# A change to a kernel

A Trainium2 kernel in Tile for eight cores. Each change is traced through the code before it is run; then its result is given, and at the end why.

## The inputs

From the reference program:

~~~python
D_MODEL = 1024
BATCH = 1
SEQ = 2048
DEPTH = 1
CHUNK = 64
POOL_WIDTH = D_MODEL // 2
POOL_GROUPS = 4
POOL_GROUP_DIM = POOL_WIDTH // POOL_GROUPS
POOL_WINDOWS = (2, 4, 8, 16)
CONV_WIDTH = D_MODEL // 2
CONV_K = 31
D_FF = 4 * D_MODEL
IN_COLS = POOL_WIDTH + 2 * CONV_WIDTH + 2 * D_MODEL
EPS = 1e-6
kernel_name = "hybrid_pool_conformer_conv_gated_block"
_drawn_inputs = setup_float32
def setup_float32(seed: int = 0) -> dict:
    key = jax.random.key(0)
    ks = jax.random.split(key, 20)
    L, D = DEPTH, D_MODEL
    nrm = lambda k, shape, fan_in: jax.random.normal(k, shape, jnp.float32) * (fan_in ** -0.5)
    gain = lambda k, shape: 1.0 + 0.05 * jax.random.normal(k, shape, jnp.float32)
    return {
        "x": jax.random.normal(ks[0], (BATCH, SEQ, D), jnp.float32),
        "norm_mix_pre": gain(ks[1], (L, D)),
        "w_in": nrm(ks[2], (L, D, IN_COLS), D),
        "pool_w": nrm(ks[3], (L, POOL_GROUPS, POOL_GROUP_DIM, POOL_GROUP_DIM), POOL_GROUP_DIM),
        "pool_scale": gain(ks[4], (L, POOL_WIDTH)),
        "w_pool_out": nrm(ks[5], (L, POOL_WIDTH, D), POOL_WIDTH),
        "conv_w": nrm(ks[6], (L, CONV_K, CONV_WIDTH), CONV_K),
        "conv_b": 0.02 * jax.random.normal(ks[7], (L, CONV_WIDTH), jnp.float32),
        "conv_ln_g": gain(ks[8], (L, CONV_WIDTH)),
        "conv_ln_b": 0.02 * jax.random.normal(ks[9], (L, CONV_WIDTH), jnp.float32),
        "w_conv_out": nrm(ks[10], (L, CONV_WIDTH, D), CONV_WIDTH),
        "w_o": nrm(ks[11], (L, D, D), D),
        "norm_mix_post": gain(ks[12], (L, D)),
        "norm_mlp_pre": gain(ks[13], (L, D)),
        "w_up": nrm(ks[14], (L, D, D_FF), D),
        "w_down": nrm(ks[15], (L, D_FF, D), D_FF),
        "norm_mlp_post": gain(ks[16], (L, D)),
    }
def setup_float32(seed=0):
    import zlib
    import numpy as np
    out = dict(_drawn_inputs(seed))
    spreads = {}
    factors = {'conv_b': 3.583, 'conv_ln_b': 6.818}
    for name, (base, spread) in spreads.items():
        noise = np.random.default_rng([zlib.crc32(name.encode()), seed]).standard_normal(out[name].shape)
        drawn = base * np.exp(spread * noise) if base else spread * noise
        out[name] = __import__('jax').numpy.asarray(drawn.astype(out[name].dtype))
    for name, factor in factors.items():
        out[name] = (out[name] * factor).astype(out[name].dtype)
    return out
def setup_inputs():
    return {k: jnp.asarray(v).astype(jnp.bfloat16) for k, v in setup_float32(0).items()}
~~~

## The kernel

This version passes the check below.

~~~python
import contextlib
import numpy as np
import concourse.bass as bass
from concourse import mybir
from concourse.libnrt import PhysicalAddress, get_dma_mask_from_physical, logical_to_physical_core_id
BF = mybir.dt.bfloat16
F32 = mybir.dt.float32
ACT = mybir.ActivationFunctionType
ALU = mybir.AluOpType
D = 1024
S = 2048
R = 256
H = 32
HU = 16
RH = R + H
RU = R + HU
EPS = 1e-6
KB = 1024
VW = 280
def input_shard_spec():
    return {"x": (None, ("core_a", "core_b", "hbm"), None)}
def _consts():
    t = np.zeros((8, 128, 64), np.float32)
    for c in range(8):
        for g, w in enumerate((2, 4, 8, 16)):
            for i in range(16):
                t[c, :, g * 16 + i] = 1.0 / min(c * R + i + 1, w)
    return t
def _sums():
    p = np.arange(128)
    return (p[:, None] % 32 == p[None, :] % 32).astype(np.float32)
def kernel(tc, ins, outs):
    nc = tc.nc
    out = outs[0]
    x = ins["x"]
    pid_a = nc.scalar.partition_id()
    cst_d = nc.inline_tensor(_consts(), name="cst_tab")
    sum_d = nc.inline_tensor(_sums(), name="sum_tab")
    with contextlib.ExitStack() as ctx:
        cp = ctx.enter_context(tc.sbuf_pool(name="cp", bufs=1))
        sp = ctx.enter_context(tc.sbuf_pool(name="sp", bufs=2))
        E0 = 136 * KB
        SL = [8 * KB * i for i in range(13)]
        G0 = 104 * KB
        offs = {}
        def at(name, shape, dt_, off):
            offs[name] = off
            return cp.tile(shape, dt_, name=name, tag=name, offset=off)
        eoff = [E0]
        def seq(name, shape, dt_):
            n = mybir.dt.size(dt_)
            for d_ in shape[1:]:
                n *= d_
            t = at(name, shape, dt_, eoff[0])
            eoff[0] += (n + 31) // 32 * 32
            return t
        ps = ctx.enter_context(tc.psum_pool(name="ps", bufs=4))
        pn = ctx.enter_context(tc.psum_pool(name="pn", bufs=4))
        def pst(name, dt_=F32):
            return ps.tile([128, 512], dt_, name=name, tag="mm")
        def nat(name):
            return pn.tile([128, 512], F32, name=name, tag="nat")
        xa = seq("xa", [128, 2, D], BF)
        cst = seq("cst", [128, 64], F32)
        idf = seq("idf", [128, 128], F32)
        idb = seq("idb", [128, 128], BF)
        g1r = seq("g1r", [8, 128], BF)
        for i in range(2):
            for h in (0, 512):
                nc.sync.dma_start(out=xa[:, i, h:h + 512], in_=x[0, 128 * i:128 * i + 128, h:h + 512])
        vrow = seq("vrow", [64, 128], BF)
        nc.gpsimd.dma_start(out=g1r[:], in_=ins["norm_mix_pre"][0, :].rearrange("(r p) -> r p", p=128))
        nc.scalar.preload_act_table(ACT.Sigmoid)
        nc.gpsimd.memset(idb[:], 1.0)
        nc.gpsimd.affine_select(idb[:], idb[:], [[1, 128]], ALU.is_equal, 0.0, base=0, channel_multiplier=-1)
        nc.gpsimd.dma_start(out=vrow[16:32, :], in_=ins["conv_w"][0, 27:31, :].rearrange("k (r p) -> (k r) p", p=128))
        cwr = seq("cwr", [112, 4, 32], BF)
        w_in = ins["w_in"][0, :, :].rearrange("(k p) n -> p k n", p=128)
        def after(inst, prev):
            tc.add_manual_dep(inst.ins, prev.ins.name, mybir.DependencyInfo(mybir.DependencyClass.NoSync, mybir.DependencyReason.DATA), reason="order")
            return inst
        chain = []
        def big(t_ap, src, depth=2):
            d = nc.sync.dma_start(out=t_ap, in_=src)
            if len(chain) >= depth:
                tc.add_manual_dep(d.ins, chain[-depth], mybir.DependencyInfo(mybir.DependencyClass.Sync, mybir.DependencyReason.DATA), reason="load depth")
            chain.append(d.ins.name)
        def wload(src, k, n, nm, off, depth=2):
            t = at(nm, [128, k, n], BF, off)
            big(t[:], src, depth)
            return t
        wglu = []
        for c, cuts in ((1, (0, 1, 2, 4, 6, 8)), (0, (0, 2, 4, 6, 8))):
            t = at(f"wglu{c}", [128, 8, 512], BF, SL[c])
            for k0, k1 in zip(cuts, cuts[1:]):
                big(t[:, k0:k1, :], w_in[:, k0:k1, 512 + c * 512:1024 + c * 512], 6)
            wglu.append(t)
        wgate, wa = wglu
        cw = ins["conv_w"]
        for j in range(4):
            nc.sync.dma_start(out=cwr[:, j, :], in_=cw[0, j:28:4, :].rearrange("q (G c) -> q G c", c=32))
        wpool = at("wpool", [128, 8, 512], BF, SL[2])
        for h in range(2):
            big(wpool[:, :, 256 * h:256 * h + 256], w_in[:, :, 256 * h:256 * h + 256], 5)
        for nm, r0, n in (("pool_scale", 0, 4), ("conv_b", 4, 4), ("conv_ln_g", 8, 4), ("conv_ln_b", 12, 4)):
            nc.sync.dma_start(out=vrow[r0:r0 + n, :], in_=ins[nm][0, :].rearrange("(r p) -> r p", p=128))
        nc.sync.dma_start(out=vrow[32:64, :], in_=ins["norm_mlp_pre"][0:1, :].rearrange("o (r p) -> o r p", p=128).to_broadcast([4, 8, 128]))
        wg = [wload(w_in[:, :, 1536 + 512 * i: 1536 + 512 * (i + 1)], 8, 512, f"wg{i}", SL[3 + i], 3 - i) for i in range(2)]
        wg += [wload(w_in[:, :, 1536 + 512 * i: 1536 + 512 * (i + 1)], 8, 512, f"wg{i}", SL[3 + i]) for i in range(2, 4)]
        pw = seq("pw", [128, 4, 128], BF)
        nc.sync.dma_start(out=pw[:], in_=ins["pool_w"][0, :, :, :].rearrange("g c d -> c g d"))
        wpo = wload(ins["w_pool_out"][0, :, :].rearrange("(k p) n -> p k n", p=128), 4, 1024, "wpo", SL[7])
        wco = wload(ins["w_conv_out"][0, :, :].rearrange("(k p) n -> p k n", p=128), 4, 1024, "wco", SL[8])
        w_o = ins["w_o"][0, :, :].rearrange("(k p) n -> p k n", p=128)
        wo = [wload(w_o[:, 4 * i:4 * i + 4, :], 4, 1024, f"wo{i}", SL[9 + i]) for i in range(2)]
        w_up = ins["w_up"][0, :, :].rearrange("(k p) n -> p k n", p=128)
        def load_up(i):
            return wload(w_up[:, :, 512 * i:512 * (i + 1)], 8, 512, f"wup{i}", SL[(11, 0, 1, 2, 3, 4, 12, 5)[i]])
        wup = [load_up(0)]
        ones = seq("ones", [128, 128], BF)
        nc.vector.memset(ones[:], 1.0)
        F32R = mybir.dt.float32r
        mhalf = seq("mhalf", [128, 2], F32)
        nc.vector.memset(mhalf[:], -0.5)
        epst = seq("epst", [128, 1], F32)
        nc.vector.memset(epst[:], EPS)
        warm = at("warm", [128, 512], BF, SL[12])
        nc.vector.memset(warm[:], 0.0)
        ones32 = at("ones32", [128, 128], F32, SL[12] + KB)
        nc.vector.memset(ones32[:], 1.0)
        nc.vector.tensor_copy(idf[:], idb[:])
        eye = seq("eye", [128, 32], F32)
        nc.vector.tensor_tensor(eye[:], idf[:, 0:32], idf[:, 32:64], ALU.add)
        for b in (2, 3):
            leye = nc.vector.tensor_tensor(eye[:], eye[:], idf[:, 32 * b:32 * b + 32], ALU.add)
        hv = seq("hv", [128, 4, H], BF)
        hu = seq("hu", [128, 4, HU], F32)
        nc.vector.memset(hv[:], 0.0)
        nc.vector.memset(hu[:], 0.0)
        ROWS = ((0, 64), (64, 64), (128, 64), (192, 32), (224, 32))
        NG = len(ROWS)
        WID = [D * n // 128 for _, n in ROWS]
        goff = [128 * r0 for r0, _ in ROWS]
        everys = [at(f"every{i}", [128, 8, WID[i]], BF, G0 + goff[i]) for i in range(NG)]
        cc = ctx.enter_context(tc.collective(replica_groups=[list(range(8))], shared_outs=[t[:] for t in (hv, hu, *everys)], sems=2 + NG - 2 + 4))
        def arms(engines):
            for arm in tc.SwitchCoreId(engines, n=256):
                rank = arm.logical % 8
                base = arm.logical - rank
                phys = [logical_to_physical_core_id(base + r, arm.node_id_4) for r in range(8)]
                yield arm, rank, phys
        def send(arm, phys, rank, to, dst, src, sem):
            pa = PhysicalAddress.from_phys(phys[to], node_id=arm.node_id_4)
            cc.remote_dma(dst, src, remote_sem=sem, pid=pa.pnc, routing_id=pa.rid, dma_engine_mask=get_dma_mask_from_physical(phys[rank], phys[to]))
        def count(phys, frm, to):
            return get_dma_mask_from_physical(phys[frm], phys[to]).bit_count()
        pw0 = pst("pwarm")
        for i in range(4):
            nc.tensor.matmul(pw0[:], lhsT=ones[:], rhs=warm[:], start=True, stop=True)
        def pow_half(dst, src, w):
            return nc.gpsimd.tensor_tensor(dst, src, mhalf[:src.shape[0], :w], ALU.pow)
        def small(nm):
            return sp.tile([128, 1], F32, name=nm, tag=nm)
        def mean_sq(sa, sb, nm, prev=None):
            ms = small(nm)
            f_ = nc.vector.tensor_scalar(sa[:], sa[:], 1.0 / D, EPS, ALU.mult, ALU.add)
            if prev:
                after(f_, prev)
            nc.vector.tensor_scalar(ms[:], sb[:], 1.0 / D, sa[:], ALU.mult, ALU.add)
            rs = sp.tile([128, 1], F32, name=nm + "r", tag=nm + "r")
            pow_half(rs[:], ms[:], 1)
            return rs
        F32R = mybir.dt.float32r
        hT = seq("hT", [128, 8, R], BF)
        offM = eoff[0]
        eoff[0] += 4608
        offV = eoff[0]
        eoff[0] += 16 * KB + 1280
        jk = [at(f"jk{i}", [128, D], BF, offV + 2 * KB * i) for i in range(4)]
        g1T = seq("g1T", [128, 8], F32)
        sx = [[small(f"sx{i}{h}") for h in range(2)] for i in range(2)]
        def sumsq(i, dv=None, ac=None):
            d = nc.vector.tensor_tensor_reduce(jk[2 * i][:, :512], xa[:, i, :512], xa[:, i, :512], 1.0, 0.0, ALU.mult, ALU.add, sx[i][0][:])
            a = nc.scalar.activation(jk[2 * i + 1][:, :512], xa[:, i, 512:], ACT.Square, accum_out=sx[i][1][:])
            after(d, dv)
            if ac:
                after(a, ac)
        def rdiag(i):
            rs = mean_sq(sx[i][0], sx[i][1], f"n1{i}", dv)
            nc.vector.tensor_scalar(dfx[:, 128 * i:128 * i + 128], idf[:], rs[:], None, ALU.mult)
        sumsq(0, leye)
        pTs = [pn.tile([128, 2, R], BF, name="pT", tag="nat") for _ in range(4)]
        for i in range(2):
            for k in (0, 2, 1, 3, 4, 6, 5, 7):
                xt = nc.tensor.transpose(pTs[2 * (k // 4) + k % 2][:, k // 2 % 2, 128 * i:128 * i + 128], xa[:, i, k * 128:(k + 1) * 128], idb[:])
                if i == 1 and k == 2:
                    ptg = pst("ptg", BF)
                    after(nc.tensor.transpose(ptg[:, :8], g1r[:], idb[:8, :8]), xt)
                    nc.vector.tensor_copy(g1T[:], ptg[:, :8])
        for k in range(0, 8, 2):
            dv = nc.vector.tensor_scalar(hT[:, k, :], pTs[2 * (k // 4)][:, k // 2 % 2, :], g1T[:, k:k + 1], None, ALU.mult)
            ac = nc.scalar.activation(hT[:, k + 1, :], pTs[2 * (k // 4) + 1][:, k // 2 % 2, :], ACT.Copy, scale=g1T[:, k + 1:k + 2])
        sumsq(1, dv, ac)
        dfx = sp.tile([128, R], F32, name="dfx", tag="dfx", bufs=1)
        rdiag(0)
        rdiag(1)
        def mm(p, w, rhs, nk):
            for k in range(nk):
                nc.tensor.matmul(p, lhsT=w(k), rhs=rhs(k), start=(k == 0), stop=(k == nk - 1))
        v = seq("v", [128, 4, RH], BF)
        vs = seq("vs", [128, 4, R], BF)
        bc1 = seq("bc1", [128, R], F32)
        def scaled(p):
            t = sp.tile([128, R], F32, name="rl", tag="f1k", bufs=5)
            nc.vector.tensor_tensor(t[:], p[:, :R], bc1[:], ALU.mult)
            return t
        pgs = [pst("pg") for _ in range(4)]
        for k in range(8):
            for ct in range(4):
                lg = nc.tensor.matmul(pgs[ct][:, :R], lhsT=wgate[:, k, ct * 128:ct * 128 + 128], rhs=hT[:, k, :], start=(k == 0), stop=(k == 7))
        pas = {}
        def glu_a(cs, ks):
            for k in ks:
                for c_ in cs:
                    if k == 0:
                        pas[c_] = nat("pa")
                    m_ = nc.tensor.matmul(pas[c_][:, :R], lhsT=wa[:, k, c_ * 128:c_ * 128 + 128], rhs=hT[:, k, :], start=(k == 0), stop=(k == 7))
            return m_
        lg = glu_a(range(4), range(0, 1))
        pbx = pgs[3][:, R:]
        after(nc.tensor.matmul(pbx, lhsT=ones32[:].bitcast(F32R), rhs=dfx[:].bitcast(F32R), start=True, stop=True), lg)
        nc.scalar.copy(bc1[:], pbx[:, :R])
        hTn = at("hTn", [128, 8, R], BF, SL[1])
        for k in range(8):
            nc.gpsimd.tensor_tensor(hTn[:, k, :], hT[:, k, :], bc1[:], ALU.mult)
        sgs = []
        for ct in range(4):
            sg = sp.tile([128, R], BF, name="sg", tag="bh", bufs=4)
            lsg = nc.scalar.activation(sg[:], scaled(pgs[ct])[:], ACT.Sigmoid)
            sgs.append(sg)
        glu_a(range(4), range(1, 4))
        glu_a((0, 1), range(4, 8))
        for ct in range(4):
            if ct == 2:
                glu_a((2, 3), range(4, 8))
            pa = pas[ct]
            nc.vector.tensor_tensor(v[:, ct, H:], scaled(pa)[:], sgs[ct][:], ALU.mult)
            if ct == 2:
                pt = pst("pt", BF)
                nc.tensor.transpose(pt[:, 128:240], cwr[:].rearrange("p j c -> p (j c)"), idb[:112, :112])
                wq = seq("wq", [128, 112], BF)
                nc.vector.tensor_copy(wq[:], pt[:, 128:240])
                wst = at("wst", [128, 112, 32], BF, SL[12])
                for h in range(4):
                    hs = slice(28 * h, 28 * h + 28)
                    nc.gpsimd.tensor_tensor(wst[:, hs, :], eye[:, None, :].to_broadcast([128, 28, 32]),
                                            wq[:, hs, None].to_broadcast([128, 28, 32]), ALU.mult)
        V = at("V", [128, 4, 4, VW], BF, offV)
        offs["ups"] = offV
        sga = at("sga", [128, 8, R], BF, offV + 9088)
        sgb = at("sgb", [128, 8, R], BF, offV + 9088 + 4 * KB)
        after(nc.scalar.dma_start(out=cst[:], in_=cst_d[bass.ds(pid_a, 1), :, :].rearrange("o p f -> (o p) f")), lsg)
        vsd = seq("vsd", [128, 4, H], BF)
        nc.vector.tensor_copy(vsd[:], v[:, :, R:])
        for arm, rank, phys in arms([mybir.EngineType.Pool]):
            if rank < 7:
                send(arm, phys, rank, rank + 1, hv[:], vsd[:], cc.sems[0])
            else:
                cc.wait_entry_barrier(synchronizes=[hv[:]])
            if rank > 0:
                cc.wait_inc(cc.sems[0], count(phys, rank - 1, rank), acquire=[hv[:]])
        us, lus = [], []
        usd = seq("usd", [128, 4, HU], F32)
        for g in range(4):
            pu = pst("pu")
            mm(pu[:, :R], lambda k: wpool[:, k, g * 128:(g + 1) * 128], lambda k: hT[:, k, :], 8)
            u = at(f"u{g}", [128, RU], F32, offM + 1152 * g)
            lu = nc.vector.tensor_tensor(u[:, HU:], pu[:, :R], bc1[:], ALU.mult)
            nc.scalar.copy(usd[:, g, :], u[:, RU - HU:])
            us.append(u)
            lus.append(lu)
        vT = seq("vT", [128, 64], F32)
        vTb = seq("vTb", [128, 64], BF)
        def vtrans(b, prev):
            b = slice(b, b + 32)
            for i in range(0, 128, 32):
                prev = after(nc.vector.transpose(vTb[i:i + 32, b], vrow[b, i:i + 32]), prev)
            return nc.vector.tensor_copy(vT[:, b], vTb[:, b])
        vtrans(0, lus[2])
        cx = at("cx", [128, 4, R], F32, SL[0])
        for ct in range(4):
            nc.vector.tensor_scalar(cx[:, ct, :], v[:, ct, H:], vT[:, 28 + ct:29 + ct], vT[:, 4 + ct:5 + ct], ALU.mult, ALU.add)
            for sh in (1, 2):
                w_ = vT[:, 28 - 4 * sh + ct:29 - 4 * sh + ct]
                lcx = nc.vector.scalar_tensor_tensor(cx[:, ct, sh:], v[:, ct, H:RH - sh], w_, cx[:, ct, sh:], ALU.mult, ALU.add)
        for arm, rank, phys in arms([mybir.EngineType.Pool]):
            if rank < 7:
                send(arm, phys, rank, rank + 1, hu[:], usd[:], cc.sems[1])
            if rank > 0:
                cc.wait_inc(cc.sems[1], count(phys, rank - 1, rank), acquire=[hu[:]])
        def replicas(g, js):
            for j in js:
                replicas.last = nc.vector.tensor_copy(V[32 * j:32 * j + 32, g, :, :], v[32 * g:32 * g + 32, :, 2 + j:2 + j + VW])
        pooled = seq("pooled", [128, 4, R], BF)
        mixed = seq("mixed", [128, 4, R], BF)
        vcb = seq("vcb", [128, 4, R], BF)
        vsq = seq("vsq", [128, 4, R], BF)
        def gates(dst, half, ts, prev=None):
            for t in ts:
                pgt = pst("pgt")
                w = wg[half * 2 + t // 4]
                for k in range(8):
                    nc.tensor.matmul(pgt[:, :R], lhsT=w[:, k, (t % 4) * 128:(t % 4) * 128 + 128], rhs=hTn[:, k, :], start=(k == 0), stop=(k == 7))
                sg_ = nc.scalar.activation(dst[:, t, :], pgt[:, :R], ACT.Sigmoid)
                if prev:
                    after(sg_, prev)
        gates(sga, 0, range(4))
        after(nc.vector.tensor_copy(v[:, :, 0:H], hv[:]), lcx)
        for i in range(8):
            if i < 7:
                gates(*((sga, 0, [4 + i]) if i < 4 else (sgb, 1, [i - 4])))
            replicas(i // 2, (0, 1) if i % 2 == 0 else (2, 3))
        for sh in (1, 2):
            t = sp.tile([128, 4, 2], F32, name="cxt", tag="cxt")
            lcx = nc.vector.tensor_tensor(t[:, :, :sh], v[:, :, H - sh:H], vT[:, 28 - 4 * sh:32 - 4 * sh, None].to_broadcast([128, 4, sh]), ALU.mult)
            after(lcx, replicas.last)
            lcx = nc.vector.tensor_tensor(cx[:, :, 0:sh], cx[:, :, 0:sh], t[:, :, :sh], ALU.add)
        accv, accq = [], []
        lcv = None
        for ct in range(4):
            pc = pst("pc")
            for q in range(7):
                for g in range(4):
                    c_ = nc.tensor.matmul(pc[32 * g:32 * g + 32, :R], lhsT=wst[:, q * 16 + ct * 4 + g, :], rhs=V[:, g, ct, 4 * q:4 * q + R],
                                     start=(q == 0), stop=(q == 6), tile_position=(0, 32 * g))
                    if lcv:
                        after(c_, lcv)
                    lcv = c_
            nc.vector.tensor_tensor(vcb[:, ct, :], pc[:, :R], cx[:, ct, :], ALU.add)
            nc.scalar.activation(vsq[:, ct, :], vcb[:, ct, :], ACT.Square)
            if ct:
                for src, acc, eng in ((vcb, accv, nc.vector), (vsq, accq, nc.gpsimd)):
                    if ct == 1:
                        acc.append(sp.tile([128, R], F32, name="acc", tag="f1k", bufs=5))
                    if ct == 3:
                        acc.append(sp.tile([128, R], BF, name="acb", tag="acb", bufs=2))
                    a_ = eng.tensor_tensor(acc[-1][:], src[:, 0, :] if ct == 1 else acc[0][:], src[:, ct, :], ALU.add)
                    if src is vcb:
                        lacc = a_
        for g in (3, 2, 1, 0):
            eng = nc.gpsimd if g < 3 else nc.vector
            u = us[g]
            ch = eng.tensor_copy(u[:, 0:HU], hu[:, g, :])
            if g == 3:
                after(ch, replicas.last)
            cur, lo = u, 0
            for j in range(g + 1):
                sh = 1 << j
                nxt = sp.tile([128, RH], F32, name=f"ws{j}", tag="wsd" if g == 3 else "wsp")
                lo += sh
                eng.tensor_tensor(nxt[:, lo:RU], cur[:, lo:RU], cur[:, lo - sh:RU - sh], ALU.add)
                cur = nxt
            wn = 2 << g
            tmp = sp.tile([128, 16], F32, name="ptmp")
            eng.tensor_tensor(tmp[:], cur[:, HU:HU + 16], cst[:, g * 16:16 + g * 16], ALU.mult)
            eng.tensor_tensor(pooled[:, g, 0:16], tmp[:], u[:, HU:HU + 16], ALU.subtract)
            lpl = after(nc.vector.scalar_tensor_tensor(pooled[:, g, 16:], cur[:, HU + 16:RU], 1.0 / wn, u[:, HU + 16:], ALU.mult, ALU.subtract), lcx if g == 2 else lacc)
        vtrans(32, lpl)
        gates(sgb, 1, [3, 4])
        st = pst("st")
        for c0, acc in ((0, accv), (R, accq)):
            nc.tensor.matmul(st[:, c0:c0 + R], lhsT=ones[:], rhs=acc[1][:], start=True, stop=True)
        mu = seq("mu", [128, R], F32)
        lmu = nc.scalar.activation(mu[:], st[:, 0:R], ACT.Copy, scale=1.0 / 512)
        var = seq("var", [128, R], F32)
        nc.vector.tensor_tensor(var[:], mu[:], mu[:], ALU.mult)
        nc.vector.scalar_tensor_tensor(var[:], st[:, R:], 1.0 / 512, var[:], ALU.mult, ALU.subtract)
        lvar = nc.vector.tensor_scalar(var[:], var[:], 0.0, None, ALU.max)
        lts = after(nc.scalar.preload_act_table(ACT.Abs_reciprocal_sqrt), lmu)
        lrs = var
        lars = nc.scalar.activation(lrs[:], var[:], ACT.Abs_reciprocal_sqrt, bias=epst[:])
        lts = after(nc.scalar.preload_act_table(ACT.Sigmoid), lars)
        for g in range(4):
            pm = nat("pm")
            nc.tensor.matmul(pm[:, :R], lhsT=pw[:, g, :], rhs=pooled[:, g, :], start=True, stop=True)
            lmx = after(nc.vector.tensor_scalar(mixed[:, g, :], pm[:, :R], vT[:, g:g + 1], None, ALU.mult), lvar)
        cen = []
        for ct in range(4):
            t1 = sp.tile([128, R], F32, name="cen", tag="f1k", bufs=5)
            c_ = nc.gpsimd.tensor_tensor(t1[:], vcb[:, ct, :], mu[:], ALU.subtract)
            cen.append(t1)
        gates(sgb, 1, range(5, 8), lts)
        yls = at("yl", [128, 4, R], BF, offV)
        for ct in range(4):
            lyl = after(nc.vector.tensor_tensor(yls[:, ct, :], cen[ct][:], lrs[:], ALU.mult), lmx)
        for ct in range(4):
            yl = yls[:, ct, :]
            t4 = sp.tile([128, R], BF, name="ln4", tag="bh", bufs=4)
            lid = nc.scalar.activation(t4[:], yl, ACT.Sigmoid, scale=vT[:, 8 + ct:9 + ct], bias=vT[:, 12 + ct:13 + ct])
            ya = sp.tile([128, R], BF, name="ya", tag="acb", bufs=2)
            lya = nc.gpsimd.tensor_scalar(ya[:], yl, vT[:, 8 + ct:9 + ct], vT[:, 12 + ct:13 + ct], ALU.mult, ALU.add)
            after(nc.vector.tensor_tensor(vs[:, ct, :], ya[:], t4[:], ALU.mult), lyl)
        wup += [load_up(i) for i in range(1, 8)]
        after(nc.scalar.preload_act_table(ACT.Abs_reciprocal_sqrt), lid)
        def rrms(dst, src, bias, scale=1.0 / D):
            nc.scalar.activation(dst, src, ACT.Abs_reciprocal_sqrt, scale=scale, bias=bias)
        mg = at("mg", [128, 8, R], BF, offM)
        for t in range(8):
            pA = pst("pA")
            mm(pA[:, :R], lambda k: wpo[:, k, t * 128:(t + 1) * 128], lambda k: mixed[:, k, :], 4)
            nc.vector.tensor_tensor(mg[:, t, :], pA[:, :R], sga[:, t, :], ALU.mult)
        for t in range(8):
            pB = pst("pB")
            mm(pB[:, :R], lambda k: wco[:, k, t * 128:(t + 1) * 128], lambda k: vs[:, k, :], 4)
            t5 = sp.tile([128, R], BF, name="mb", tag="bh", bufs=4)
            nc.vector.tensor_tensor(t5[:], pB[:, :R], sgb[:, t, :], ALU.mult)
            nc.vector.tensor_tensor(mg[:, t, :], t5[:], mg[:, t, :], ALU.add)
        gpost = seq("gpost", [128, D], BF)
        after(nc.gpsimd.dma_start(out=gpost[:], in_=ins["norm_mix_post"][0:1, :].to_broadcast([128, D])), lya)
        w_dn = ins["w_down"][0, :, :].rearrange("(k p) n -> p k n", p=128)
        def load_dn(i):
            return wload(w_dn[:, 4 * i:4 * i + 4, :], 4, 1024, f"wdn{i}", SL[(6, 7, 8, 9, 10, 11, 0, 1)[i]])
        wdn = [load_dn(i) for i in range(3)]
        x1 = at("x1", [128, 2, D], F32, offs["pooled"])
        x1b = at("x1b", [128, 2, D], BF, offs["v"])
        h2T = at("h2T", [128, 8, R], BF, offs["hT"])
        r24 = seq("r24", [128, 2, 2], F32)
        ups = at("ups", [128, 32, R], BF, offV)
        rs_o = [None, None]
        po_sq = {}
        def oproj(rt, h, ks=range(8)):
            hs = slice(h * 512, h * 512 + 512)
            if ks[0] == 0:
                po_sq[rt, h] = (nat("po"), small("ss" + "ab"[h]))
            po, sq = po_sq[rt, h]
            for k in ks:
                nc.tensor.matmul(po[:], lhsT=mg[:, k, rt * 128:(rt + 1) * 128], rhs=wo[k // 4][:, k % 4, hs], start=(k == 0), stop=(k == 7))
            if ks[-1] == 7:
                jk = sp.tile([128, D], BF, name="junk", tag="junk", bufs=1)
                nc.scalar.activation(jk[:, :512], po[:], ACT.Square, accum_out=sq[:])
                nc.vector.tensor_tensor(x1[:, rt, hs], po[:], gpost[:, hs], ALU.mult)
        def onorm(rt):
            sa, sb = po_sq[rt, 0][1], po_sq[rt, 1][1]
            rs_o[rt] = small(f"rso{rt}")
            nc.vector.tensor_scalar(sa[:], sa[:], 1.0 / D, EPS, ALU.mult, ALU.add)
            rrms(rs_o[rt][:], sb[:], sa[:])
            for h in range(2):
                hs = slice(h * 512, h * 512 + 512)
                nc.vector.scalar_tensor_tensor(x1b[:, rt, hs], x1[:, rt, hs], rs_o[rt][:], xa[:, rt, hs], ALU.mult, ALU.add)
        def trans(rt):
            for h in range(2):
                p = ps.tile([128, 4, 128], BF, name="p2T", tag="mm")
                for k in range(4):
                    nc.tensor.transpose(p[:, k, :], x1b[:, rt, (h * 4 + k) * 128:(h * 4 + k + 1) * 128], idb[:])
                if h == 0:
                    nc.vector.tensor_tensor(h2T[:, 0:4, rt * 128:(rt + 1) * 128], p[:], vT[:, 32:36, None].to_broadcast([128, 4, 128]), ALU.mult)
                else:
                    for k in range(4, 8):
                        nc.scalar.activation(h2T[:, k, rt * 128:(rt + 1) * 128], p[:, k - 4, :], ACT.Copy, scale=vT[:, 32 + k:33 + k])
        h2t = at("h2t", [128, 8, 128], BF, offs["mu"])
        def dtrans(js, prev):
            for j in js:
                for i in range(4):
                    prev = after(nc.vector.transpose(h2t[32 * i:32 * i + 32, :, 32 * j:32 * j + 32],
                                                     x1b[32 * j:32 * j + 32, 1, :].rearrange("r (t i c) -> i r t c", i=4, c=32)[i]), prev)
            return prev
        def dscale():
            for k in range(4):
                nc.scalar.activation(h2T[:, k, 128:], h2t[:, k, :], ACT.Copy, scale=vT[:, 32 + k:33 + k])
            return nc.vector.tensor_tensor(h2T[:, 4:8, 128:], h2t[:, 4:8, :], vT[:, 36:40, None].to_broadcast([128, 4, 128]), ALU.mult)
        def norm2(rt):
            jk = sp.tile([128, D], BF, name="junk", tag="junk", bufs=1)
            s2 = small("s2")
            nc.scalar.activation(jk[:], x1b[:, rt, :], ACT.Square, accum_out=s2[:])
            nc.vector.tensor_scalar(s2[:], s2[:], 1.0 / D, EPS, ALU.mult, ALU.add)
            nc.vector.reciprocal(r24[:, rt, 0:1], s2[:])
            nc.vector.scalar_tensor_tensor(r24[:, rt, 1:2], r24[:, rt, 0:1], 1.0 / D, r24[:, rt, 0:1], ALU.mult, ALU.mult)
        def up_mm(p, f, rs_):
            w = wup[f // 4]
            mm(p, lambda k: w[:, k, (f % 4) * 128:(f % 4) * 128 + 128], lambda k: h2T[:, k, rs_], 8)
        def up_quad(rt, f0):
            p = nat("pq")
            for i in range(4):
                up_mm(p[:, i * 128:(i + 1) * 128], f0 + i, slice(rt * 128, rt * 128 + 128))
            return p
        def up_quad_evac(rt, f0, p):
            t = at(f"rl{rt}_{f0}", [128, 4, 128], F32, offs["mg"] + 2 * KB * (f0 // 4 % 2))
            r_ = nc.vector.tensor_scalar(t[:], p[:].rearrange("p (f r) -> p f r", f=4), 0.0, None, ALU.max)
            nc.scalar.activation(ups[:, f0:f0 + 4, rt * 128:(rt + 1) * 128], t[:], ACT.Square)
            return r_
        oproj(0, 0)
        oproj(0, 1)
        onorm(0)
        oproj(1, 0)
        oproj(1, 1, range(0, 5))
        trans(0)
        oproj(1, 1, range(5, 8))
        onorm(1)
        norm2(0)
        ld = up_quad_evac(0, 0, up_quad(0, 0))
        for n in range(1, 6):
            p = up_quad(0, 4 * n)
            if n < 5:
                ld = dtrans([n - 1], ld)
            if n == 4:
                ld = after(dscale(), ld)
            ld = after(up_quad_evac(0, 4 * n, p), ld)
        norm2(1)
        for n in range(6):
            lup = up_quad_evac(1, 4 * n, up_quad(1, 4 * n))
            if n in (2, 4):
                rt = n // 2 - 1
                after(nc.vector.scalar_tensor_tensor(x1[:, rt, :], x1[:, rt, :], rs_o[rt][:], xa[:, rt, :], ALU.mult, ALU.add), lup)
        wdn += [load_dn(i) for i in (3, 4, 5, 6, 7)]
        for f in range(24, 32):
            pf = pst("pf")
            up_mm(pf[:, :R], f, slice(0, R))
            rl = sp.tile([128, R], F32, name="rl", tag="f1k", bufs=5)
            lup = nc.vector.tensor_scalar(rl[:], pf[:, :R], 0.0, None, ALU.max)
            nc.scalar.activation(ups[:, f, :], rl[:], ACT.Square)
        assert eoff[0] <= 208 * KB - 15 * KB, eoff[0] / KB
        sums = seq("sums", [128, 128], F32)
        after(nc.gpsimd.dma_start(out=sums[:], in_=sum_d[:, :]), lya)
        gmlp = seq("gmlp", [128, D], BF)
        after(nc.gpsimd.dma_start(out=gmlp[:], in_=ins["norm_mlp_post"][0:1, :].to_broadcast([128, D])), lya)
        gms = {}
        for n in (64, 32):
            w_ = D * n // 128
            gms[n] = at(f"gm{n}", [128, w_], BF, offs["xa"] + (0 if n == 64 else KB))
            for q in range(128 // n):
                after(nc.vector.tensor_copy(gms[n][n * q:n * q + n, :], gmlp[n * q:n * q + n, w_ * q:w_ * q + w_]), lup)
        res, fgs, xg, rg = [], [], [], []
        for i, (r0, n) in enumerate(ROWS):
            w_ = WID[i]
            res.append(everys[i][:, 0, :])
            fgs.append(at(f"fg{i}", [128, w_], F32, SL[2] + goff[i] // 4))
            xg.append(at(f"xg{i}", [128, w_], F32, SL[3] + goff[i] // 4))
            rg.append(seq(f"rg{i}", [128, 2], F32))
            for q in range(128 // n):
                nc.vector.tensor_copy(rg[i][n * q:n * q + n, :], r24[r0 % 128:r0 % 128 + n, r0 // 128, :])
                nc.vector.tensor_copy(xg[i][n * q:n * q + n, :], x1[r0 % 128:r0 % 128 + n, r0 // 128, w_ * q:w_ * q + w_])
        nc.vector.tensor_scalar(sums[:], sums[:], rg[NG - 1][:, 1:2], None, ALU.mult)
        sqs = {}
        def dn(i, ks):
            r0, n = ROWS[i]
            w_ = WID[i]
            if ks[0] == 0:
                sqs[i] = (nat("pd"), small("ssq"))
            pd = sqs[i][0]
            for k in ks:
                for q in range(128 // n):
                    nc.tensor.matmul(pd[n * q:n * q + n, :w_], lhsT=ups[:, k, r0:r0 + n], rhs=wdn[k // 4][:, k % 4, w_ * q:w_ * q + w_],
                                     start=(k == 0), stop=(k == 31), tile_position=(0, n * q))
        def dn_sq(i):
            pd, sq = sqs[i]
            w_ = WID[i]
            jk = sp.tile([128, D], BF, name="junk", tag="junk", bufs=1)
            nc.scalar.activation(jk[:, :w_], pd[:, :w_], ACT.Square, accum_out=sq[:])
        def dn_sum(i):
            rs = small("rsd")
            sq = sqs[i][1]
            n = ROWS[i][1]
            if i == NG - 1:
                pt_ = pst("psum")
                nc.tensor.matmul(pt_[:, 0:1], lhsT=sums[:].bitcast(F32R), rhs=sq[:].bitcast(F32R), start=True, stop=True)
                rrms(rs[:], pt_[:, 0:1], epst[:], 1.0)
                return rs
            if n == 32:
                t = small("sqp")
                for p0, p1 in ((0, 64), (64, 0)):
                    nc.vector.tensor_tensor(t[p0:p0 + 64, :], sq[p0:p0 + 64, :], sq[p1:p1 + 64, :], ALU.add)
                sq = t
            o = small("sqo")
            for p0 in range(0, 128, n):
                p1 = p0 ^ n
                nc.vector.tensor_tensor(o[p0:p0 + n, :], sq[p0:p0 + n, :], sq[p1:p1 + n, :], ALU.add)
            rrms(rs[:], o[:], epst[:], rg[i][:, 1:2])
            return rs
        def dn_fg(i):
            pd = sqs[i][0]
            w_ = WID[i]
            nc.vector.scalar_tensor_tensor(fgs[i][:], pd[:, :w_], rg[i][:, 0:1], gms[ROWS[i][1]][:], ALU.mult, ALU.mult)
        def store(i, eng, qs):
            r0, n = ROWS[i]
            Q = 128 // n
            o = out[0, :, :].rearrange("(r x) (q c) -> q x r c", r=8, q=Q)[:, r0:r0 + n, :, :]
            if qs is None:
                eng.dma_start(out=o[:, :, 0, :], in_=everys[i][:, 0, :])
                return
            for q in qs:
                eng.dma_start(out=o[q][:, 1:, :], in_=everys[i][n * q:n * q + n, 1:, :])
        def gather(*gs):
            tail = gs[-1] == NG - 1
            cuts = (0, 1, 2, 3, 4) if tail else (0, 4)
            parts = [(q0, q1, next(gsems)) for q0, q1 in zip(cuts, cuts[1:])]
            for arm, rank, phys in arms([mybir.EngineType.Pool, mybir.EngineType.SP]):
                if rank:
                    if tail:
                        for j in range(NG - 1):
                            nc.gpsimd.memset(everys[j][0:1, 0, 0:1], 0.0)
                    for q0, q1, sem in parts:
                        for i in gs:
                            ps_ = slice(32 * q0, 32 * q1)
                            send(arm, phys, rank, 0, everys[i][ps_, rank, :], res[i][ps_, :], sem)
                else:
                    for i in gs:
                        store(i, nc.gpsimd if tail else nc.sync, None)
                    for q0, q1, sem in parts:
                        cc.wait_inc(sem, len(gs) * sum(count(phys, r, 0) for r in range(1, 8)), acquire=[everys[i][32 * q0:32 * q1, 1:, :] for i in gs])
                        for i in gs:
                            Q = 128 // ROWS[i][1]
                            for q in range(Q * q0 // 4, Q * q1 // 4):
                                store(i, nc.gpsimd if tail and q == 1 else nc.sync, (q,))
        gsems = iter(cc.sems[2:])
        dn(0, range(32))
        dn_sq(0)
        dn_fg(0)
        for i in range(NG):
            if i + 1 < NG:
                dn(i + 1, range(8))
            rs = dn_sum(i)
            if i == NG - 1:
                dn_fg(i)
            nc.vector.scalar_tensor_tensor(res[i], fgs[i][:], rs[:], xg[i][:], ALU.mult, ALU.add)
            if i:
                gather(*((0, 1) if i == 1 else (i,)))
            if i + 1 < NG:
                dn(i + 1, range(8, 32))
                dn_sq(i + 1)
                if i + 2 < NG:
                    dn_fg(i + 1)
~~~

## The check

Each version is built for the chip and then run in the instruction-level simulator with its race detector on. The run must end, and the outputs must be finite and agree with the reference within bounds. A version can fail by a data race, a semaphore race, a deadlock, NaN or inf, wrong values, a read of memory that it has not written, or a refusal by the build. The simulator fills memory that was never written with NaN and refuses most reads of bytes that still belong to an earlier tile. Tile gives a tile its slot at its first write; tiles of one tag take their slots in the order in which the code first writes them, while other ready work may be reordered; a deadlock over slots is found when the kernel is built.

## Change 1, to the kernel above

~~~diff
--- before.py
+++ after.py
@@ -74,6 +74,7 @@
         nc.gpsimd.memset(idb[:], 1.0)
         nc.gpsimd.affine_select(idb[:], idb[:], [[1, 128]], ALU.is_equal, 0.0, base=0, channel_multiplier=-1)
         nc.gpsimd.dma_start(out=vrow[16:32, :], in_=ins["conv_w"][0, 27:31, :].rearrange("k (r p) -> (k r) p", p=128))
+        nc.gpsimd.dma_start(out=vrow[40:64, :], in_=ins["norm_mix_post"][0:1, :].rearrange("o (r p) -> o r p", p=128).to_broadcast([3, 8, 128]))
         cwr = seq("cwr", [112, 4, 32], BF)
         w_in = ins["w_in"][0, :, :].rearrange("(k p) n -> p k n", p=128)
         def after(inst, prev):
@@ -104,7 +105,7 @@
             big(wpool[:, :, 256 * h:256 * h + 256], w_in[:, :, 256 * h:256 * h + 256], 5)
         for nm, r0, n in (("pool_scale", 0, 4), ("conv_b", 4, 4), ("conv_ln_g", 8, 4), ("conv_ln_b", 12, 4)):
             nc.sync.dma_start(out=vrow[r0:r0 + n, :], in_=ins[nm][0, :].rearrange("(r p) -> r p", p=128))
-        nc.sync.dma_start(out=vrow[32:64, :], in_=ins["norm_mlp_pre"][0:1, :].rearrange("o (r p) -> o r p", p=128).to_broadcast([4, 8, 128]))
+        nc.sync.dma_start(out=vrow[32:40, :], in_=ins["norm_mlp_pre"][0, :].rearrange("(r p) -> r p", p=128))
         wg = [wload(w_in[:, :, 1536 + 512 * i: 1536 + 512 * (i + 1)], 8, 512, f"wg{i}", SL[3 + i], 3 - i) for i in range(2)]
         wg += [wload(w_in[:, :, 1536 + 512 * i: 1536 + 512 * (i + 1)], 8, 512, f"wg{i}", SL[3 + i]) for i in range(2, 4)]
         pw = seq("pw", [128, 4, 128], BF)
@@ -201,9 +202,15 @@
             dv = nc.vector.tensor_scalar(hT[:, k, :], pTs[2 * (k // 4)][:, k // 2 % 2, :], g1T[:, k:k + 1], None, ALU.mult)
             ac = nc.scalar.activation(hT[:, k + 1, :], pTs[2 * (k // 4) + 1][:, k // 2 % 2, :], ACT.Copy, scale=g1T[:, k + 1:k + 2])
         sumsq(1, dv, ac)
+        xT0t = sp.tile([128, D], BF, name="xT0", tag="junk", bufs=1)
+        xT0 = xT0t[:].rearrange("p (a c b r) -> p a c b r", a=2, c=2, b=2)
+        for q in (0, 1):
+            nc.scalar.copy(xT0[:, 0, q, :, :], pTs[q][:, :, 0:128])
         dfx = sp.tile([128, R], F32, name="dfx", tag="dfx", bufs=1)
         rdiag(0)
         rdiag(1)
+        for q in (0, 1):
+            nc.vector.tensor_copy(xT0[:, 1, q, :, :], pTs[2 + q][:, :, 0:128])
         def mm(p, w, rhs, nk):
             for k in range(nk):
                 nc.tensor.matmul(p, lhsT=w(k), rhs=rhs(k), start=(k == 0), stop=(k == nk - 1))
@@ -427,6 +434,60 @@
         r24 = seq("r24", [128, 2, 2], F32)
         ups = at("ups", [128, 32, R], BF, offV)
         rs_o = [None, None]
+        gg = seq("gg", [128, 8], F32)
+        nc.vector.tensor_tensor(gg[:], vT[:, 32:40], vT[:, 40:48], ALU.mult)
+        xg0 = at("xg0T", [128, 8, 128], F32, SL[6])
+        tb = at("tb", [128, 8, 128], F32, SL[6] + 4 * KB)
+        sb = at("sb", [128, 8, 128], BF, offs["pooled"])
+        rsT = at("rsT", [128, 128], F32, offs["pooled"] + 2 * KB)
+        for a in range(2):
+            for b in range(2):
+                for c in range(2):
+                    k = 4 * a + 2 * b + c
+                    nc.gpsimd.tensor_scalar(xg0[:, k, :], xT0[:, a, c, b, :], vT[:, 32 + k:33 + k], None, ALU.mult)
+        po0 = [nat("po") for _ in range(4)]
+        def oproj_t():
+            def om(t, ks):
+                for k in ks:
+                    nc.tensor.matmul(po0[t % 4][:, t // 4 * 128:t // 4 * 128 + 128], lhsT=wo[k // 4][:, k % 4, t * 128:t * 128 + 128], rhs=mg[:, k, 0:128],
+                                     start=(k == 0), stop=(k == 7))
+            for t in range(4):
+                om(t, range(7))
+            for t in range(4):
+                om(t, (7,))
+            acc = None
+            for b in range(4):
+                om(4 + b, range(8))
+                sq = sp.tile([128, R], F32, name="osq", tag="f1k", bufs=5)
+                nc.scalar.activation(sq[:], po0[b][:, :R], ACT.Square)
+                for t in (b, 4 + b):
+                    nc.vector.tensor_scalar(tb[:, t, :], po0[b][:, t // 4 * 128:t // 4 * 128 + 128], gg[:, t:t + 1], None, ALU.mult)
+                if b:
+                    nx = sp.tile([128, R], BF, name="oacb", tag="acb", bufs=2) if b == 3 else sp.tile([128, R], F32, name="oac", tag="f1k", bufs=5)
+                    nc.vector.tensor_tensor(nx[:], acc[:], sq[:], ALU.add)
+                    acc = nx
+                else:
+                    acc = sq
+            return acc
+        def onorm_t(acc):
+            for h in range(2):
+                nc.tensor.matmul(po0[0][:, 256:384], lhsT=ones[:], rhs=acc[:, 128 * h:128 * h + 128], start=(h == 0), stop=(h == 1))
+            for h in range(2):
+                nc.tensor.matmul(po0[1][:, 256:257], lhsT=acc[:, 128 * h:128 * h + 128], rhs=ones[:, 0:1], start=(h == 0), stop=(h == 1))
+            rrms(rsT[:], po0[0][:, 256:384], epst[:])
+            rs_o[0] = small("rso0")
+            rrms(rs_o[0][:], po0[1][:, 256:257], epst[:])
+            for eng, k0, k1 in ((nc.gpsimd, 5, 8), (nc.vector, 0, 2), (nc.vector, 2, 5)):
+                eng.tensor_tensor(tb[:, k0:k1, :], tb[:, k0:k1, :], rsT[:, None, :].to_broadcast([128, k1 - k0, 128]), ALU.mult)
+                eng.tensor_tensor(h2T[:, k0:k1, 0:128], tb[:, k0:k1, :], xg0[:, k0:k1, :], ALU.add)
+            for t in range(8):
+                nc.scalar.activation(sb[:, t, :], po0[t % 4][:, t // 4 * 128:t // 4 * 128 + 128], ACT.Copy, scale=vT[:, 40 + t:41 + t])
+        def dback(js, prev):
+            for j in js:
+                for i in range(4):
+                    prev = after(nc.vector.transpose(x1b[32 * j:32 * j + 32, 0, :].rearrange("r (t i c) -> i r t c", i=4, c=32)[i],
+                                                     sb[32 * i:32 * i + 32, :, 32 * j:32 * j + 32]), prev)
+            return prev
         po_sq = {}
         def oproj(rt, h, ks=range(8)):
             hs = slice(h * 512, h * 512 + 512)
@@ -447,16 +508,6 @@
             for h in range(2):
                 hs = slice(h * 512, h * 512 + 512)
                 nc.vector.scalar_tensor_tensor(x1b[:, rt, hs], x1[:, rt, hs], rs_o[rt][:], xa[:, rt, hs], ALU.mult, ALU.add)
-        def trans(rt):
-            for h in range(2):
-                p = ps.tile([128, 4, 128], BF, name="p2T", tag="mm")
-                for k in range(4):
-                    nc.tensor.transpose(p[:, k, :], x1b[:, rt, (h * 4 + k) * 128:(h * 4 + k + 1) * 128], idb[:])
-                if h == 0:
-                    nc.vector.tensor_tensor(h2T[:, 0:4, rt * 128:(rt + 1) * 128], p[:], vT[:, 32:36, None].to_broadcast([128, 4, 128]), ALU.mult)
-                else:
-                    for k in range(4, 8):
-                        nc.scalar.activation(h2T[:, k, rt * 128:(rt + 1) * 128], p[:, k - 4, :], ACT.Copy, scale=vT[:, 32 + k:33 + k])
         h2t = at("h2t", [128, 8, 128], BF, offs["mu"])
         def dtrans(js, prev):
             for j in js:
@@ -471,7 +522,7 @@
         def norm2(rt):
             jk = sp.tile([128, D], BF, name="junk", tag="junk", bufs=1)
             s2 = small("s2")
-            nc.scalar.activation(jk[:], x1b[:, rt, :], ACT.Square, accum_out=s2[:])
+            nc.scalar.activation(jk[:], (x1b if rt else x1)[:, rt, :], ACT.Square, accum_out=s2[:])
             nc.vector.tensor_scalar(s2[:], s2[:], 1.0 / D, EPS, ALU.mult, ALU.add)
             nc.vector.reciprocal(r24[:, rt, 0:1], s2[:])
             nc.vector.scalar_tensor_tensor(r24[:, rt, 1:2], r24[:, rt, 0:1], 1.0 / D, r24[:, rt, 0:1], ALU.mult, ALU.mult)
@@ -488,15 +539,12 @@
             r_ = nc.vector.tensor_scalar(t[:], p[:].rearrange("p (f r) -> p f r", f=4), 0.0, None, ALU.max)
             nc.scalar.activation(ups[:, f0:f0 + 4, rt * 128:(rt + 1) * 128], t[:], ACT.Square)
             return r_
-        oproj(0, 0)
-        oproj(0, 1)
-        onorm(0)
-        oproj(1, 0)
-        oproj(1, 1, range(0, 5))
-        trans(0)
-        oproj(1, 1, range(5, 8))
+        oacc = oproj_t()
+        oproj(1, 0, range(6))
+        onorm_t(oacc)
+        oproj(1, 0, range(6, 8))
+        oproj(1, 1)
         onorm(1)
-        norm2(0)
         ld = up_quad_evac(0, 0, up_quad(0, 0))
         for n in range(1, 6):
             p = up_quad(0, 4 * n)
@@ -508,9 +556,13 @@
         norm2(1)
         for n in range(6):
             lup = up_quad_evac(1, 4 * n, up_quad(1, 4 * n))
-            if n in (2, 4):
-                rt = n // 2 - 1
-                after(nc.vector.scalar_tensor_tensor(x1[:, rt, :], x1[:, rt, :], rs_o[rt][:], xa[:, rt, :], ALU.mult, ALU.add), lup)
+            if n < 4:
+                lup = dback([n], lup)
+            if n == 4:
+                after(nc.vector.scalar_tensor_tensor(x1[:, 0, :], x1b[:, 0, :], rs_o[0][:], xa[:, 0, :], ALU.mult, ALU.add), lup)
+                norm2(0)
+            if n == 5:
+                after(nc.vector.scalar_tensor_tensor(x1[:, 1, :], x1[:, 1, :], rs_o[1][:], xa[:, 1, :], ALU.mult, ALU.add), lup)
         wdn += [load_dn(i) for i in (3, 4, 5, 6, 7)]
         for f in range(24, 32):
             pf = pst("pf")
~~~

### Trace

1. Hunks in order.
 - vrow: a gpsimd load of `vrow[40:64, :]` is added, and the sync load shrinks to `vrow[32:40, :]`.
 - xT0: a new tile of tag "junk" (bufs=1) takes copies of `pTs` for rows 0 to 127.
 - New block: `gg`, `xg0T` and `tb` in SL[6], `sb` and `rsT` at `offs["pooled"]`, four `nat` tiles `po0`, and `oproj_t`, `onorm_t`, `dback`.
 - `trans` is removed.
 - `norm2` reads x1 for rt 0.
 - The call sequence uses `oproj_t`/`onorm_t`, and `norm2(0)` moves into the second quad loop.
 - In that loop `dback` is added and the x1 updates move.

2. vrow. Does every row still have a writer? Rows 0 to 15 come from the four small loads, 16 to 31 from conv_w, 32 to 39 from norm_mlp_pre, and 40 to 63 from three copies of eight rows of norm_mix_post, 24 rows in all. `vtrans(32, lpl)` transposes rows 32 to 63 into `vT[:, 32:64]`. Columns 32 to 39 are therefore the pre gain and 40 to 47 the post gain, as `gg` and `sb` use them. Both are written under the name vT before `gg` in code order.

3. xT0. The view is [a, c, b, r], that is 2·2·2·128 = 1024 elements, matching D. `pTs[2*(k//4)+k%2][:, k//2%2, :]` holds block k = 4a + 2b + c. The copies put `pTs[q]` at a=0, c=q and `pTs[2+q]` at a=1, c=q, over both b. The reader takes `xT0[:, a, c, b, :]` with k = 4a+2b+c, so it agrees. Each copy reads one PSUM operand on scalar or vector, which is legal. The next "junk" user is `oproj(1, 0)`, after the gpsimd readers of xT0.

4. Space. The only growth is `gg`, 32 bytes. At the assert the sequence is 139264 + 53120 = 192384, against 197632. After sums, gmlp and the five rg tiles it ends at 195104, and of the about 212,800 usable bytes about 17,700 remain for sp. Its large tags take 15872 and the small ones about 1300 at 32-byte padding. No new tag is added, so the total still fits.

5. `oproj_t` accumulation. For t = 0 to 3, k 0 to 6 go to columns 0 to 127 of four different banks, then k = 7 closes each. Only then does `om(4 + b, range(8))` start in columns 128 to 255 of bank b. The Trainium skill's PSUM page warns that a start clears the written-bits of the whole bank. Group b is already complete and its data stays, so nothing is lost. In `onorm_t`, columns 256 onward open single groups in banks 0 and 1 in turn. No partial sum is harmed.

6. Arithmetic. `sq` holds squares of tiles b and 4+b. After b = 3, `acc` is a bf16 [128, 256] whose halves are summed by two matmuls with ones. This gives the row sum over 1024 features, both broadcast across partitions and as a column. `rrms` scales by 1/D. `tb` is po·gg·rs, and `xg0` is x·gain, so h2T receives gain·(x + rs·gpost·po). The values agree with the removed path.

7. The `nat` slots. po0 fills all four. `oproj(1, 0, range(6))` calls `nat("po")`, which needs the slot of one of these four. Each is still used later in code by `onorm_t`: `po0[0]`, for one, by the broadcast matmul into columns 256:384, by the `rrms` that reads it and by the `sb` copies for t = 0 and 4. Is this a cycle? The `onorm_t` matmuls do not depend on `oproj(1, 0)`, and other ready work may be reordered, so it resolves. One consequence remains: the rt 1 matmuls begin only after the `sb` copies that read one of these four tiles have run, so `sb` is first written before `po` of rt 1 is.

8. `sb` against x1. `x1 = at("x1", [128, 2, D], F32, offs["pooled"])` is one tile of 8192 bytes per partition from `offs["pooled"]`. `sb` is 8·128·2 = 2048 bytes at the same offset, and `rsT` 512 bytes at +2048. Both lie within x1's rt 0 half. Does a clash arise if x1 is only written in its rt 1 half at first? The first write of x1 is now in `oproj(1, 0, range(6, 8))`: `nc.vector.tensor_tensor(x1[:, rt, hs], po[:], ...)` with rt = 1. A tile gets its slot at its first write and the slot is the whole tile, so the write requires all 8192 bytes, `sb`'s included. By step 7 `sb` already holds them.

9. When is `sb` released? Its last reader is `dback([3], ...)`, in the second quad loop. Each `dback([n], lup)` is ordered by `after(..., prev)` behind `lup = up_quad_evac(1, 4 * n, up_quad(1, 4 * n))`. `up_quad(1, ...)` reads `h2T[:, k, 128:256]`, written by `dscale` from `h2t`, written by `dtrans` from `x1b[32*j:..., 1, :]`. `onorm(1)` writes that from `x1[:, 1, hs]`. So x1's first write waits for `sb`'s release, that waits for `dback`, and `dback` waits for x1's first write. The ring closes.

10. Could x1 come first instead? Then `sb` would wait for x1's release. x1 is read by `norm2(0)` and the `xg` copies after `x1[:, 0, :]` is formed from `x1b[:, 0, :]`, which `dback` fills from `sb`. That is a ring too. Neither order works.

11. SL[6], the remaining place. `wdn = [load_dn(i) for i in range(3)]` puts wdn0 at SL[6], 8192 bytes, and stands earlier in code than the first writes of `xg0T` and `tb`, which cover the same 8192 bytes. If wdn0's load takes the slot first, `xg0` must wait for the last `dn` read of wdn0. That read needs ups, hence h2T, hence xg0. If xg0 happens to be scheduled first, wdn0 merely waits. This one depends on the schedule.

12. x1b and the late update. `dback` writes `x1b[:, 0, :]` with 32×32 transposes of bf16 in SBUF. For fixed i the destination [32, 8, 32] matches the source `sb[32i:32i+32, :, 32j:32j+32]`, and features t·128 + i·32 + c land correctly. No fault is found there.

13. Weighing. The ring of steps 8 and 9 stands on every schedule, since step 7 places `sb` ahead of x1 and step 10 rules out the other order. The SL[6] clash is possible besides and is of the same kind. Arithmetic, operands and space close. The forecast is a deadlock over slots, expected to be found when the kernel is built.

Verdict before the run: it deadlocks (chance of passing: 10 in 100).

### Result

The version deadlocked.

~~~text
concourse.bass_interp.DeadlockException: Deadlock detected!
Tile po_2060 (needed by I-2062, InstMatmult from kernel.py::498) is waiting for a slot of tag 'nat' of pool 'pn' (bufs=4); all of that tag's slots are held by po_1969, po_1970, po_1971, po_1972.
Tile xg0T_1957 (needed by I-1961, InstTensorScalarPtr from kernel.py::447) is waiting for a slot of tag 'xg0T' (without tag= or offset=, a tile's tag is its name) of pool 'cp' (bufs=1); live tiles on the bytes of that tag's free slots: wdn0_1944.
Tile tb_1958 (needed by I-2016, InstTensorScalarPtr from kernel.py::464) is waiting for a slot of tag 'tb' (without tag= or offset=, a tile's tag is its name) of pool 'cp' (bufs=1); live tiles on the bytes of that tag's free slots: wdn0_1944.
Tile wdn3_2595 (needed by I-2596, InstDMACopy from kernel.py::85) is waiting for a slot of tag 'wdn3' (without tag= or offset=, a tile's tag is its name) of pool 'cp' (bufs=1); live tiles on the bytes of that tag's free slots: wo0_162.
Tile wdn4_2597 (needed by I-2598, InstDMACopy from kernel.py::85) is waiting for a slot of tag 'wdn4' (without tag= or offset=, a tile's tag is its name) of pool 'cp' (bufs=1); live tiles on the bytes of that tag's free slots: wo1_164.
If the tiles on a line above must be live at the same time, raise bufs= for their tag or give some of them another tag.
If tiles on the same bytes must be live at the same time, give one of them other bytes, for example with offset= or a larger ring window.
Core 0, ins I-2017, InstTensorScalarPtr from kernel.py::464 deadlocked waiting for instruction I-2016, InstTensorScalarPtr from kernel.py::464 to start in instruction I-2017
Core 0, ins I-2029, InstTensorScalarPtr from kernel.py::464 deadlocked waiting for instruction I-2028, InstTensorScalarPtr from kernel.py::464 to start in instruction I-2029
Core 0, ins I-2063, InstMatmult from kernel.py::498 deadlocked waiting for instruction I-2062, InstMatmult from kernel.py::498 to start in instruction I-2063
[cut]
~~~

## Trying a fix

Step 11: wdn0_1944 holds SL[6]'s 8192 bytes, so xg0T_1957 and tb_1958 wait; first writes follow program order. Step 7's po0 tiles, po_1969 to po_1972, therefore keep po_2060 waiting. Steps 8 and 9's sb/x1 ring remains behind it: load wdn0 later and split x1.

~~~diff
--- before.py
+++ after.py
@@ -428,6 +428,5 @@
         def load_dn(i):
             return wload(w_dn[:, 4 * i:4 * i + 4, :], 4, 1024, f"wdn{i}", SL[(6, 7, 8, 9, 10, 11, 0, 1)[i]])
-        wdn = [load_dn(i) for i in range(3)]
-        x1 = at("x1", [128, 2, D], F32, offs["pooled"])
+        x1 = [at(f"x1_{i}", [128, D], F32, offs["pooled"] + 4 * KB * i) for i in range(2)]
         x1b = at("x1b", [128, 2, D], BF, offs["v"])
         h2T = at("h2T", [128, 8, R], BF, offs["hT"])
@@ -500,5 +499,5 @@
                 jk = sp.tile([128, D], BF, name="junk", tag="junk", bufs=1)
                 nc.scalar.activation(jk[:, :512], po[:], ACT.Square, accum_out=sq[:])
-                nc.vector.tensor_tensor(x1[:, rt, hs], po[:], gpost[:, hs], ALU.mult)
+                nc.vector.tensor_tensor(x1[rt][:, hs], po[:], gpost[:, hs], ALU.mult)
         def onorm(rt):
             sa, sb = po_sq[rt, 0][1], po_sq[rt, 1][1]
@@ -508,5 +507,5 @@
             for h in range(2):
                 hs = slice(h * 512, h * 512 + 512)
-                nc.vector.scalar_tensor_tensor(x1b[:, rt, hs], x1[:, rt, hs], rs_o[rt][:], xa[:, rt, hs], ALU.mult, ALU.add)
+                nc.vector.scalar_tensor_tensor(x1b[:, rt, hs], x1[rt][:, hs], rs_o[rt][:], xa[:, rt, hs], ALU.mult, ALU.add)
         h2t = at("h2t", [128, 8, 128], BF, offs["mu"])
         def dtrans(js, prev):
@@ -523,5 +522,5 @@
             jk = sp.tile([128, D], BF, name="junk", tag="junk", bufs=1)
             s2 = small("s2")
-            nc.scalar.activation(jk[:], (x1b if rt else x1)[:, rt, :], ACT.Square, accum_out=s2[:])
+            nc.scalar.activation(jk[:], x1b[:, rt, :] if rt else x1[0][:], ACT.Square, accum_out=s2[:])
             nc.vector.tensor_scalar(s2[:], s2[:], 1.0 / D, EPS, ALU.mult, ALU.add)
             nc.vector.reciprocal(r24[:, rt, 0:1], s2[:])
@@ -543,4 +542,5 @@
         oproj(1, 0, range(6))
         onorm_t(oacc)
+        wdn = [load_dn(i) for i in range(3)]
         oproj(1, 0, range(6, 8))
         oproj(1, 1)
@@ -560,8 +560,8 @@
                 lup = dback([n], lup)
             if n == 4:
-                after(nc.vector.scalar_tensor_tensor(x1[:, 0, :], x1b[:, 0, :], rs_o[0][:], xa[:, 0, :], ALU.mult, ALU.add), lup)
+                after(nc.vector.scalar_tensor_tensor(x1[0][:], x1b[:, 0, :], rs_o[0][:], xa[:, 0, :], ALU.mult, ALU.add), lup)
                 norm2(0)
             if n == 5:
-                after(nc.vector.scalar_tensor_tensor(x1[:, 1, :], x1[:, 1, :], rs_o[1][:], xa[:, 1, :], ALU.mult, ALU.add), lup)
+                after(nc.vector.scalar_tensor_tensor(x1[1][:], x1[1][:], rs_o[1][:], xa[:, 1, :], ALU.mult, ALU.add), lup)
         wdn += [load_dn(i) for i in (3, 4, 5, 6, 7)]
         for f in range(24, 32):
@@ -591,5 +591,5 @@
             for q in range(128 // n):
                 nc.vector.tensor_copy(rg[i][n * q:n * q + n, :], r24[r0 % 128:r0 % 128 + n, r0 // 128, :])
-                nc.vector.tensor_copy(xg[i][n * q:n * q + n, :], x1[r0 % 128:r0 % 128 + n, r0 // 128, w_ * q:w_ * q + w_])
+                nc.vector.tensor_copy(xg[i][n * q:n * q + n, :], x1[r0 // 128][r0 % 128:r0 % 128 + n, w_ * q:w_ * q + w_])
         nc.vector.tensor_scalar(sums[:], sums[:], rg[NG - 1][:, 1:2], None, ALU.mult)
         sqs = {}
~~~

The wdn0 load now follows every use of xg0T and tb in code, so it waits for them. The rt 1 half of x1 no longer covers sb or rsT; the rt 0 half is first written after dback([3], ...). The halves keep the same 8192 bytes, so space is unchanged. A fault in the new transposes or PSUM groups, hidden so far, is the remaining risk, and is judged moderate. Chance of passing: 80 in 100.

The patched version was refused by the build.

~~~text
[INTERNAL_ERROR] [NCC_INLA001] Unhandled exception with message: === BIR verification failed ===
Reason: Instruction output is consumed by FP32r matmult I-310 but is not rounded to FP32r
Instruction: I-254
Opcode: TensorScalarPtr
Instruction Source: (TensorScalarPtr: I-254)Source Kernel "test_kernel:timed_kernel"File "kernel.py",line 191
~~~

### A second try, on top of the first

The first try's deadlock is gone: the run now stops at BIR verification, not over slots. The message names I-254, a TensorScalarPtr at line 191, which counts to the tensor_scalar in rdiag that writes dfx as plain F32. FP32r matmult I-310 is likely the pbx matmul, which takes ones32 and dfx through bitcast(F32R); a bitcast renames the bits and rounds nothing. Change 1 did not write these lines, and the message does not show why they are refused only now. The repair can supply rounded producers or a matmul that needs none. The sums matmul reads sums and sq through the same bitcast. Reading all four operands as F32 serves both places and avoids rounding a product and an activation's accumulator separately.

~~~diff
--- before.py
+++ after.py
@@ -236,5 +236,5 @@
         lg = glu_a(range(4), range(0, 1))
         pbx = pgs[3][:, R:]
-        after(nc.tensor.matmul(pbx, lhsT=ones32[:].bitcast(F32R), rhs=dfx[:].bitcast(F32R), start=True, stop=True), lg)
+        after(nc.tensor.matmul(pbx, lhsT=ones32[:], rhs=dfx[:], start=True, stop=True), lg)
         nc.scalar.copy(bc1[:], pbx[:, :R])
         hTn = at("hTn", [128, 8, R], BF, SL[1])
@@ -615,5 +615,5 @@
             if i == NG - 1:
                 pt_ = pst("psum")
-                nc.tensor.matmul(pt_[:, 0:1], lhsT=sums[:].bitcast(F32R), rhs=sq[:].bitcast(F32R), start=True, stop=True)
+                nc.tensor.matmul(pt_[:, 0:1], lhsT=sums[:], rhs=sq[:], start=True, stop=True)
                 rrms(rs[:], pt_[:, 0:1], epst[:], 1.0)
                 return rs
~~~

With both bitcasts gone the kernel has no FP32r matmult left, so the named rule has nothing to refuse. Both operands of each matmul are F32, shapes and space stay the same, and the values can only be closer to the reference. The risk is another verification fault behind this one, since the unchanged kernel passed with the bitcasts, or a fault in the new path that the simulator has not yet run. Chance of passing: 66 in 100.

The patched version passed the check.

The pass confirms that the patched version builds and gives values within bounds; it was not run on a chip. The patch cures the slot rings and meets the verifier's rule. It gives up FP32r in two matmuls and the earlier place of three wdn loads. The x1 split and the sums matmul's edit were not tested alone. The forecast's "the values can only be closer to the reference" is unproven: the check shows agreement within bounds, not which version is closer.

## Why change 1 failed

The rule that decides the case is that tiles placed by offset on the same bytes keep the code order of their first writes, and each waits for the last use of those written earlier. It is Tile's rule, so no schedule could put `xg0T` ahead of wdn0. Before the change SL[6] passed from wg3 straight to wdn0, and nothing that wdn0's readers need was first written there in between.

The build then gave a second refusal, on lines that change 1 did not write. Its verifier wants the output that an FP32r matmult consumes to be rounded to FP32r by the instruction that writes it. The first kernel passed with the same `bitcast(F32R)` lines, so what protected them there is not shown. With F32 operands the rule does not apply.

On a chip. The build stops while the instructions are being ordered, so no program exists and nothing reaches a chip.

The trace in hindsight. The outcome was right, but ranked on another cause. Step 11 holds the reported ring, which the trace set second as dependent on the schedule; code order settles it. The ring ranked first, x1 against `sb` in steps 8 to 10, is not named by the message, since I-2062 never starts and x1's first write is never reached. It follows from the same rule but was not run alone; the patched version has neither ring. Step 7's "so it resolves" holds for `nat` taken alone, since the patched version keeps the same order of `po0` and `po` and passes; in change 1 the `po0` slots stayed held because the `tb` writes, which read those tiles, waited for wdn0. Steps 2 to 4 and 6 are borne out by the pass, as far as values and space go. The trace did not look at the FP32r operands, on which the build stopped once the rings were gone.

To carry over. When new tiles are laid on bytes that a prefetched weight will use, check whether the weight's load stands earlier in the code than their first writes; if its last reader depends on them, move the load behind them in the code or give the new tiles other bytes. Clearing a deadlock only lets the build reach its later checks, and one of them may still refuse the kernel.
